# A change to a kernel

A Trainium2 kernel in Tile for eight cores. Each change is traced through the code before it is run; then its result is given, and at the end why.

## The inputs

From the reference program:

~~~python
D_MODEL = 1024
BATCH = 1
SEQ = 512
DEPTH = 2
GRID_W = 64
HEAD_DIM = 64
Q_BLOCK = 128
ROPE_THETA = 10000.0
EPS = 1e-6
A_HEADS = 8
A_KV_HEADS = 2
B_HEADS = 8
B_Q_RANK = 384
B_KV_RANK = 256
B_NOPE = 64
B_ROPE = 32
B_V = 64
C_HEADS = 16
C_WIN_ROWS = 8
C_WIN_COLS = 16
D_FF = 4 * D_MODEL
A_Q = A_HEADS * HEAD_DIM
A_KV = A_KV_HEADS * HEAD_DIM
EVEN_SPLITS = (A_Q, A_Q + A_KV, A_Q + 2 * A_KV, A_Q + 2 * A_KV + B_Q_RANK,
               A_Q + 2 * A_KV + B_Q_RANK + B_KV_RANK)
EVEN_IN = A_Q + 2 * A_KV + B_Q_RANK + B_KV_RANK + B_ROPE
MIX_WIDTH = A_HEADS * HEAD_DIM + B_HEADS * B_V
C_WIDTH = C_HEADS * HEAD_DIM
N_EVEN = (DEPTH + 1) // 2
N_ODD = DEPTH // 2
kernel_name = "hybrid_gqa_mla_natten_encoder"
_drawn_inputs = setup_float32
def setup_float32(seed: int = 0) -> dict:
    key = jax.random.key(0)
    ks = jax.random.split(key, 20)
    def w(k, shape, fan_in):
        return jax.random.normal(k, shape, jnp.float32) * (fan_in ** -0.5)
    def gain(k, shape):
        return 1.0 + 0.05 * jax.random.normal(k, shape, jnp.float32)
    return {
        "x": jax.random.normal(ks[0], (BATCH, SEQ, D_MODEL), jnp.float32),
        "norm_mix": gain(ks[1], (DEPTH, D_MODEL)),
        "ev_w_in": w(ks[2], (N_EVEN, D_MODEL, EVEN_IN), D_MODEL),
        "ev_a_q_norm": gain(ks[3], (N_EVEN, HEAD_DIM)),
        "ev_a_k_norm": gain(ks[4], (N_EVEN, HEAD_DIM)),
        "ev_b_q_norm": gain(ks[5], (N_EVEN, B_Q_RANK)),
        "ev_b_w_uq": w(ks[6], (N_EVEN, B_Q_RANK, B_HEADS * (B_NOPE + B_ROPE)), B_Q_RANK),
        "ev_b_kv_norm": gain(ks[7], (N_EVEN, B_KV_RANK)),
        "ev_b_w_ukv": w(ks[8], (N_EVEN, B_KV_RANK, B_HEADS * (B_NOPE + B_V)), B_KV_RANK),
        "ev_w_out": w(ks[9], (N_EVEN, MIX_WIDTH, D_MODEL), MIX_WIDTH),
        "od_w_qkv": w(ks[10], (N_ODD, D_MODEL, 3 * C_WIDTH), D_MODEL),
        "od_rpb": 0.1 * jax.random.normal(ks[11], (N_ODD, C_HEADS, 2 * C_WIN_ROWS - 1, 2 * C_WIN_COLS - 1), jnp.float32),
        "od_w_out": w(ks[12], (N_ODD, C_WIDTH, D_MODEL), C_WIDTH),
        "norm_ffn": gain(ks[13], (DEPTH, D_MODEL)),
        "ffn_w_up": w(ks[14], (DEPTH, D_MODEL, D_FF), D_MODEL),
        "ffn_w_down": w(ks[15], (DEPTH, D_FF, D_MODEL), D_FF),
        "final_norm": gain(ks[16], (D_MODEL,)),
    }
def setup_float32(seed=0):
    import zlib
    import numpy as np
    out = dict(_drawn_inputs(seed))
    spreads = {}
    factors = {'norm_mix': 3.628,
     'ev_a_q_norm': 8.0,
     'ev_a_k_norm': 8.0,
     'ev_b_q_norm': 8.0,
     'ev_b_kv_norm': 8.0,
     'od_rpb': 7.032}
    for name, (base, spread) in spreads.items():
        noise = np.random.default_rng([zlib.crc32(name.encode()), seed]).standard_normal(out[name].shape)
        drawn = base * np.exp(spread * noise) if base else spread * noise
        out[name] = __import__('jax').numpy.asarray(drawn.astype(out[name].dtype))
    for name, factor in factors.items():
        out[name] = (out[name] * factor).astype(out[name].dtype)
    return out
def setup_inputs():
    return {k: jnp.asarray(v).astype(jnp.bfloat16) for k, v in setup_float32(0).items()}
~~~

## The kernel

This version passes the check below.

~~~python
import numpy as np
from concourse import bass, mybir
F16 = mybir.dt.float16
BF = mybir.dt.bfloat16
F32 = mybir.dt.float32
ACTF = mybir.ActivationFunctionType
ALU = mybir.AluOpType
AX = mybir.AxisListType
ALL = ("core_a", "core_b", "hbm")
EPS = 1e-6
NEG = -30000.0
def input_shard_spec():
    return {
        "ev_b_w_uq": (None, None, ALL),
        "ev_b_w_ukv": (None, None, ALL),
        "od_rpb": (None, ALL, None, None),
        "ffn_w_up": (None, None, ALL),
        "ffn_w_down": (None, ALL, None),
    }
def _rope_tables(dim, scale):
    t = np.arange(512)
    half = dim // 2
    q = half // 2
    inv = 10000.0 ** (-np.arange(0, half, 2, dtype=np.float32) / half)
    cs, sn = [], []
    for pos in (t // 64, t % 64):
        ang = pos[:, None].astype(np.float32) * inv[None, :].astype(np.float32)
        c, s = np.cos(ang), np.sin(ang)
        cs += [c, c]
        sn += [-s, s]
    return (np.concatenate(cs, 1) * scale).astype(np.float32), (np.concatenate(sn, 1) * scale).astype(np.float32)
def _masks():
    m = np.full((3, 128, 256), NEG, np.float32)
    for k, b in enumerate((0, 1, 3)):
        for q in range(128):
            qc = 16 * b + 8 * (q // 64) + q % 8
            cs = min(max(qc - 8, 0), 48)
            for j in range(256):
                kc = 16 * b - 8 + 8 * (j // 64) + j % 8
                if 0 <= kc < 64 and cs <= kc < cs + 16:
                    m[k, q, j] = 0.0
    return m
def kernel(tc, ins, outs):
    nc = tc.nc
    out = outs[0]
    G = [list(range(8))]
    pid = nc.partition_id()
    x = ins["x"]
    w_in = ins["ev_w_in"]
    cA, sA = _rope_tables(64, 1.0)
    cB, sB = _rope_tables(32, 1.0)
    sc_b = 96.0 ** -0.5
    tabA = nc.inline_tensor(np.stack([cA, sA], 1), name="ropeA")
    tabB = nc.inline_tensor(np.stack([cB, sB], 1), name="ropeB")
    sel_np = np.zeros((128, 4, 64), np.float32)
    for r in range(8):
        for j in range(4):
            for p in range(16):
                sel_np[r * 16 + p, j, 16 * j + p] = 1.0
    cst_np = np.concatenate([np.eye(128, dtype=np.float32), sel_np.reshape(128, 256)], 1)
    cst = nc.inline_tensor(cst_np, name="cst")
    mask_d = nc.inline_tensor(_masks().astype(np.float16).transpose(1, 0, 2).copy(), name="maskt")
    from contextlib import ExitStack
    es = ExitStack()
    P = es.enter_context(tc.sbuf_pool(name="sb", bufs=1))
    W2 = es.enter_context(tc.sbuf_pool(name="wk", bufs=2))
    PS = es.enter_context(tc.psum_pool(name="ps", bufs=1))
    def psa(shape, dt=F32, name="pa"):
        return PS.tile(shape, dt, name=name, tag="a", bufs=4)
    def psb(shape, dt=F32, name="pb"):
        return PS.tile(shape, dt, name=name, tag="b", bufs=2)
    def pso(shape, dt=F32, name="po"):
        return PS.tile(shape, dt, name=name, tag="o", bufs=2)
    _n = [0]
    def sb(shape, dt, name, tag=None, bufs=None):
        return P.tile(shape, dt, name=name, tag=tag or name, **({"bufs": bufs} if bufs else {}))
    cst_sb = sb([128, 384], F32, "cst_sb")
    nc.scalar.dma_start(out=cst_sb[:], in_=cst[:, :])
    x_sb = sb([128, 4, 1024], BF, "x_sb", "xw")
    for t in range(4):
        nc.sync.dma_start(out=x_sb[:, t, :], in_=x[0, t * 128:(t + 1) * 128, :])
    gn_raw = sb([64, 128], BF, "gn_raw")
    nc.scalar.dma_start(out=gn_raw[0:16, :], in_=ins["norm_mix"].rearrange("l (k p) -> (l k) p", p=128))
    nc.scalar.dma_start(out=gn_raw[16:32, :], in_=ins["norm_ffn"].rearrange("l (k p) -> (l k) p", p=128))
    nc.scalar.dma_start(out=gn_raw[32:35, :], in_=ins["ev_b_q_norm"].rearrange("l (k p) -> (l k) p", p=128))
    nc.scalar.dma_start(out=gn_raw[35:37, :], in_=ins["ev_b_kv_norm"].rearrange("l (k p) -> (l k) p", p=128))
    wA = sb([128, 8, 192], BF, "wA")
    kv = pid // 4
    nc.sync.dma_start(out=wA[:, :, 0:64], in_=w_in[0, :, bass.ds(pid * 64, 64)].rearrange("(k p) c -> p k c", p=128))
    nc.sync.dma_start(out=wA[:, :, 64:128], in_=w_in[0, :, bass.ds(kv * 64 + 512, 64)].rearrange("(k p) c -> p k c", p=128))
    nc.sync.dma_start(out=wA[:, :, 128:192], in_=w_in[0, :, bass.ds(kv * 64 + 640, 64)].rearrange("(k p) c -> p k c", p=128))
    x_own = sb([64, 1024], BF, "x_own")
    nc.sync.dma_start(out=x_own[:], in_=x[0, bass.ds(pid * 64, 64), :])
    tA = sb([128, 4, 2, 64], F32, "tA")
    nc.scalar.dma_start(out=tA[:], in_=tabA.rearrange("(t p) a c -> p t a c", p=128))
    tB = sb([128, 4, 2, 32], F32, "tB")
    nc.scalar.dma_start(out=tB[:], in_=tabB.rearrange("(t p) a c -> p t a c", p=128))
    tBo = sb([64, 2, 32], F32, "tBo")
    nc.sync.dma_start(out=tBo[:], in_=tabB[bass.ds(pid * 64, 64), :, :])
    gqk_raw = sb([128, 2, 64], BF, "gqk_raw")
    nc.scalar.dma_start(out=gqk_raw[:, 0, :], in_=ins["ev_a_q_norm"][0:1, :].partition_broadcast(128) if False else ins["ev_a_q_norm"][0, :].partition_broadcast(128))
    nc.scalar.dma_start(out=gqk_raw[:, 1, :], in_=ins["ev_a_k_norm"][0, :].partition_broadcast(128))
    wlat = sb([128, 8, 672], BF, "wlat", "wl")
    for hh in range(2):
        nc.sync.dma_start(out=wlat[:, hh * 4:hh * 4 + 4, :], in_=w_in[0, hh * 512:(hh + 1) * 512, 768:1440].rearrange("(k p) c -> p k c", p=128))
    wuq = sb([128, 3, 96], BF, "wuq")
    nc.sync.dma_start(out=wuq[:], in_=ins["ev_b_w_uq"][0].rearrange("(k p) c -> p k c", p=128))
    wukv = sb([128, 2, 128], BF, "wukv")
    nc.sync.dma_start(out=wukv[:], in_=ins["ev_b_w_ukv"][0].rearrange("(k p) c -> p k c", p=128))
    wo0 = sb([128, 8, 1024], BF, "wo0", "wo0", 1)
    nc.sync.dma_start(out=wo0[0:64, :, :], in_=ins["ev_w_out"][0, 0:512, :].rearrange("(r f) c -> f r c", f=64))
    nc.sync.dma_start(out=wo0[64:128, :, :], in_=ins["ev_w_out"][0, 512:1024, :].rearrange("(r f) c -> f r c", f=64))
    wup, wdn = [], []
    for l in range(2):
        wup.append(sb([128, 8, 512], BF, f"wup{l}", "wl" if l else None))
        wdn.append(sb([128, 4, 1024], BF, f"wdn{l}", "xw" if l else None))
    nc.sync.dma_start(out=wup[0][:], in_=ins["ffn_w_up"][0].rearrange("(k p) c -> p k c", p=128))
    nc.sync.dma_start(out=wdn[0][:], in_=ins["ffn_w_down"][0].rearrange("(k p) c -> p k c", p=128))
    wqkv = sb([128, 8, 3, 128], BF, "wqkv")
    for i in range(3):
        nc.sync.dma_start(out=wqkv[:, :, i, :], in_=ins["od_w_qkv"][0, :, bass.ds(pid * 128 + i * 1024, 128)].rearrange("(k p) c -> p k c", p=128))
    wo1 = sb([128, 8, 1024], BF, "wo1")
    nc.sync.dma_start(out=wo1[:], in_=ins["od_w_out"][0].rearrange("(r f) c -> f r c", f=128))
    nc.sync.dma_start(out=wup[1][:], in_=ins["ffn_w_up"][1].rearrange("(k p) c -> p k c", p=128))
    nc.sync.dma_start(out=wdn[1][:], in_=ins["ffn_w_down"][1].rearrange("(k p) c -> p k c", p=128))
    gfin = sb([64, 1024], BF, "gfin")
    nc.sync.dma_start(out=gfin[:], in_=ins["final_norm"][:].partition_broadcast(64))
    msk = sb([128, 3, 256], F16, "msk")
    nc.sync.dma_start(out=msk[:], in_=mask_d[:, :, :])
    rpb_pad = nc.dram_tensor("rpb_pad", [960], BF, kind="Internal")
    nc.sync.dma_start(out=rpb_pad[16:946], in_=ins["od_rpb"][0].rearrange("h a b -> (h a b)"))
    zpad = sb([1, 16], BF, "zpad")
    nc.gpsimd.memset(zpad[:], 0.0)
    nc.sync.dma_start(out=rpb_pad[0:16].unsqueeze(0), in_=zpad[:])
    nc.sync.dma_start(out=rpb_pad[946:960].unsqueeze(0), in_=zpad[:, 0:14])
    bw = sb([128, 2, 8, 32], BF, "bw")
    rbase = rpb_pad[0:1]
    for gq in range(2):
        for rq in range(8):
            base = 16 + (7 - rq) * 31 + 7 - 8 * gq
            p0 = gq * 64 + rq * 8
            for c8 in range(8):
                src = bass.AP(rbase.tensor, rbase.offset + base - c8, [[465, 2], [31, 8], [1, 32]])
                nc.gpsimd.dma_start(out=bw[p0 + c8:p0 + c8 + 1, :, :, :], in_=src.unsqueeze(0))
    idb = sb([128, 128], BF, "idb")
    nc.vector.tensor_copy(idb[:], cst_sb[:, 0:128])
    idh = sb([128, 128], F16, "idh")
    nc.vector.tensor_copy(idh[:], cst_sb[:, 0:128])
    sel = sb([128, 4, 64], BF, "sel")
    nc.gpsimd.tensor_copy(sel[:], cst_sb[:, 128:384].rearrange("p (j c) -> p j c", j=4))
    ones = sb([128, 128], F16, "ones")
    nc.gpsimd.memset(ones[:], 1.0)
    mhalf = sb([128, 8], F32, "mhalf")
    nc.gpsimd.memset(mhalf[:], -0.5)
    pg = psa([128, 64], BF, name="pg")
    nc.tensor.transpose(pg[:, 0:37], gn_raw[0:37, :], idb[0:37, 0:37])
    gn = sb([128, 37], F32, "gn")
    nc.vector.tensor_copy(gn[:], pg[:, 0:37])
    def rsqrt_mean(ss, n, shape, name):
        t = sb(shape, F32, name + "_m")
        r = sb(shape, F32, name)
        nc.vector.tensor_scalar(t[:], ss, 1.0 / n, EPS, ALU.mult, ALU.add)
        mh = mhalf[0:shape[0], 0:1]
        nc.gpsimd.tensor_tensor(r[:], t[:], mhalf[0:shape[0], 0:shape[1]], ALU.pow)
        return r
    junk = sb([128, 1024], BF, "junk")
    ssx = sb([128, 4], F32, "ssx")
    xT = sb([128, 8, 512], F16, "xT", "hG", 2)
    for t in range(4):
        nc.scalar.activation(junk[:], x_sb[:, t, :], ACTF.Square, accum_out=ssx[:, t:t + 1])
    rsx = rsqrt_mean(ssx[:], 1024, [128, 4], "rsx")
    junko = sb([64, 1024], BF, "junko")
    sso = sb([64, 1], F32, "sso")
    nc.scalar.activation(junko[:], x_own[:], ACTF.Square, accum_out=sso[:])
    rso = rsqrt_mean(sso[:], 1024, [64, 1], "rso")
    for kt in range(8):
        px = psa([128, 512], BF, name="px")
        for t in range(4):
            nc.tensor.transpose(px[:, t * 128:(t + 1) * 128], x_sb[:, t, kt * 128:(kt + 1) * 128], idb[:])
        if kt % 2 == 0:
            nc.vector.tensor_scalar(xT[:, kt, :], px[:], gn[:, kt:kt + 1], None, ALU.mult)
        else:
            nc.scalar.activation(xT[:, kt, :], px[:], ACTF.Copy, scale=gn[:, kt:kt + 1])
    xTo = sb([128, 8, 64], F16, "xTo")
    nc.vector.tensor_copy(xTo[:], xT[:, :, bass.ds(pid * 64, 64)])
    pl0 = psa([64, 384], name="pl0")
    pl1 = psa([64, 288], name="pl1")
    for kt in range(8):
        nc.tensor.matmul(pl0[:], lhsT=xTo[:, kt, :], rhs=wlat[:, kt, 0:384], start=kt == 0, stop=kt == 7)
    for kt in range(8):
        nc.tensor.matmul(pl1[:], lhsT=xTo[:, kt, :], rhs=wlat[:, kt, 384:672], start=kt == 0, stop=kt == 7)
    ssl = sb([64, 2], F32, "ssl")
    nc.scalar.activation(junko[:, 0:384], pl0[:], ACTF.Square, scale=rso[:], accum_out=ssl[:, 0:1])
    nc.scalar.activation(junko[:, 0:256], pl1[:, 0:256], ACTF.Square, scale=rso[:], accum_out=ssl[:, 1:2])
    tl = sb([64, 2], F32, "tl")
    nc.vector.tensor_scalar(tl[:, 0:1], ssl[:, 0:1], 1.0 / 384, EPS, ALU.mult, ALU.add)
    nc.vector.tensor_scalar(tl[:, 1:2], ssl[:, 1:2], 1.0 / 256, EPS, ALU.mult, ALU.add)
    rl = sb([64, 2], F32, "rl")
    nc.gpsimd.tensor_tensor(rl[:], tl[:], mhalf[0:64, 0:2], ALU.pow)
    nc.vector.tensor_scalar(rl[:], rl[:], rso[:], None, ALU.mult)
    lat = sb([64, 736], F16, "lat")
    nc.scalar.activation(lat[:, 0:384], pl0[:], ACTF.Copy, scale=rl[:, 0:1])
    nc.vector.tensor_scalar(lat[:, 384:640], pl1[:, 0:256], rl[:, 1:2], None, ALU.mult)
    nc.gpsimd.memset(lat[:, 640:704], 0.0)
    krz = sb([64, 32], F32, "krz")
    nc.vector.tensor_scalar(krz[:], pl1[:, 256:288], rso[:], None, ALU.mult)
    def rope(dst, src, tc_, ts_, eng, tmp1, tmp2, nax, q):
        eng.tensor_tensor(tmp1, src, tc_, ALU.mult)
        for h in range(2):
            eng.tensor_tensor(
                tmp2[..., :, h, :], src[..., :, 1 - h, :], ts_[..., :, h, :], ALU.mult)
        eng.tensor_tensor(dst, tmp1, tmp2, ALU.add)
    v4 = lambda ap: ap.rearrange("p (a h c) -> p a h c", a=2, h=2)
    kt1 = sb([64, 32], F32, "kt1")
    kt2 = sb([64, 32], F32, "kt2")
    rope(v4(lat[:, 704:736]), v4(krz[:]), v4(tBo[:, 0, :]), v4(tBo[:, 1, :]), nc.vector, v4(kt1[:]), v4(kt2[:]), 2, 8)
    plt = psa([128, 6, 64], F16, name="plt")
    for i in range(5):
        nc.tensor.transpose(plt[:, i, :], lat[:, i * 128:(i + 1) * 128], idh[0:64, 0:64])
    nc.tensor.transpose(plt[0:96, 5, :], lat[:, 640:736], idh[0:64, 0:64])
    latT = sb([128, 6, 64], F16, "latT")
    nc.vector.tensor_tensor(latT[:, 0:5, :], plt[:, 0:5, :], gn[:, 32:37].unsqueeze(2).broadcast_to([128, 5, 64]), ALU.mult)
    nc.gpsimd.memset(latT[96:128, 5, :], 0.0)
    nc.vector.tensor_copy(latT[0:96, 5, :], plt[0:96, 5, :])
    latG = sb([128, 6, 8, 64], F16, "latG")
    def exch(dst, src, **kw):
        with tc.collective(replica_groups=G, shared_outs=[dst], sems=1) as cc:
            (r,) = cc.sems
            n = cc.remote_dma_broadcast_einops(dst, src, remote_sem=r, **kw)
            cc.wait_inc(r, n, acquire=[dst])
    exch(latG[:], latT[:], repeat="R p k t -> S p k R t")
    zA = sb([128, 4, 128], F32, "zA")
    VA = sb([128, 4, 128], F16, "VA")
    VB = sb([128, 4, 128], F16, "VB")
    nc.gpsimd.memset(VA[:, :, 64:128], 1.0)
    nc.gpsimd.memset(VB[:, :, 0:64], 1.0)
    for t in range(4):
        pz = psa([128, 192], name="pz")
        for kt in range(8):
            nc.tensor.matmul(pz[:], lhsT=xT[:, kt, t * 128:(t + 1) * 128], rhs=wA[:, kt, :], start=kt == 0, stop=kt == 7)
        nc.scalar.activation(zA[:, t, :], pz[:, 0:128], ACTF.Copy, scale=rsx[:, t:t + 1])
        nc.vector.tensor_scalar(VA[:, t, 0:64], pz[:, 128:192], rsx[:, t:t + 1], None, ALU.mult)
    zsq = sb([128, 4, 128], F32, "zsq", "sq2")
    nc.gpsimd.tensor_tensor(zsq[:], zA[:], zA[:], ALU.mult)
    ssA = sb([128, 8], F32, "ssA")
    nc.vector.tensor_reduce(ssA[:], zsq[:].rearrange("p t (h c) -> p (t h) c", h=2), AX.X, ALU.add)
    rsA = rsqrt_mean(ssA[:], 64, [128, 8], "rsA")
    CA = sb([128, 4, 2, 64], F32, "CA")
    SA = sb([128, 4, 2, 64], F32, "SA")
    gqk = sb([128, 2, 64], F32, "gqk")
    nc.gpsimd.tensor_scalar(gqk[:, 0, :], gqk_raw[:, 0, :], 0.125, None, ALU.mult)
    nc.gpsimd.tensor_copy(gqk[:, 1, :], gqk_raw[:, 1, :])
    for h in range(2):
        nc.gpsimd.tensor_tensor(CA[:, :, h, :], tA[:, :, 0, :], gqk[:, h, :].unsqueeze(1).broadcast_to([128, 4, 64]), ALU.mult)
        for a in range(2):
            for u in range(2):
                o0 = a * 32 + u * 16
                o1 = a * 32 + (1 - u) * 16
                nc.gpsimd.tensor_tensor(SA[:, :, h, o0:o0 + 16], tA[:, :, 1, o0:o0 + 16],
                                        gqk[:, h, o1:o1 + 16].unsqueeze(1).broadcast_to([128, 4, 16]), ALU.mult)
    ra1 = sb([128, 4, 2, 64], F32, "ra1", "u2")
    ra2 = sb([128, 4, 2, 64], F32, "ra2", "sq2")
    nc.vector.tensor_tensor(ra1[:].rearrange("p t h c -> p (t h c)"), zA[:].rearrange("p t c -> p (t c)"), CA[:].rearrange("p t h c -> p (t h c)"), ALU.mult)
    va = lambda ap: ap.rearrange("p (n u c) -> p n u c", u=2, c=16)
    z5 = va(zA[:].rearrange("p t c -> p (t c)"))
    s5 = va(SA[:].rearrange("p t h c -> p (t h c)"))
    r5 = va(ra2[:].rearrange("p t h c -> p (t h c)"))
    for u in range(2):
        nc.gpsimd.tensor_tensor(r5[:, :, u, :], z5[:, :, 1 - u, :], s5[:, :, u, :], ALU.mult)
    nc.vector.tensor_tensor(ra1[:], ra1[:], ra2[:], ALU.add)
    qkA = sb([128, 4, 2, 64], F16, "qkA")
    nc.vector.tensor_tensor(qkA[:].rearrange("p t h c -> p (t h) c"), ra1[:].rearrange("p t h c -> p (t h) c"),
                            rsA[:].unsqueeze(2).broadcast_to([128, 8, 64]), ALU.mult)
    qkTA = sb([128, 2, 512], F16, "qkTA")
    nc.gpsimd.memset(qkTA[64:128, :, :], 0.0)
    for h in range(2):
        pt = psa([64, 512], F16, name="pt")
        for t in range(4):
            nc.tensor.transpose(pt[:, t * 128:(t + 1) * 128], qkA[:, t, h, :], idh[:])
        (nc.vector.tensor_copy if h == 0 else nc.scalar.copy)(qkTA[0:64, h, :], pt[:])
    oT0 = sb([128, 512], F16, "oT0")
    def finish_head(OT, orow, oview, inview, name):
        srow = 64 - orow
        rc = W2.tile([128, 512], F32, name="rc", tag="rc")
        nc.vector.reciprocal(rc[orow:orow + 64, :], OT[srow:srow + 64, :])
        nc.vector.tensor_tensor(oview, inview(OT[orow:orow + 64, :]), inview(rc[orow:orow + 64, :]), ALU.mult)
    def attn(qT, kT, V, orow, name):
        OT = pso([128, 512], name="OT")
        for t in range(4):
            q = qT[:, t * 128:(t + 1) * 128]
            S = psa([128, 512], name="S")
            nc.tensor.matmul(S[:], lhsT=q, rhs=kT, start=True, stop=True)
            m = W2.tile([128, 1], F32, name="m", tag="m", bufs=4)
            nc.vector.tensor_reduce(m[:], S[:], AX.X, ALU.max, negate=True)
            dg = W2.tile([128, 128], F16, name="dg", tag="dg", bufs=4)
            nc.vector.tensor_scalar(dg[:], idh[:], m[:], None, ALU.mult)
            ST = psb([128, 4, 128], name="ST")
            nc.tensor.matmul(ST[:], lhsT=ones[:], rhs=dg[:].unsqueeze(1).broadcast_to([128, 4, 128]), start=True, stop=False)
            for kt in range(4):
                nc.tensor.matmul(ST[:, kt, :], lhsT=kT[:, kt * 128:(kt + 1) * 128], rhs=q, start=False, stop=kt == 3)
            pT = W2.tile([128, 4, 128], F16, name="pT", tag="pT", bufs=3)
            nc.scalar.activation(pT[:], ST[:], ACTF.Exp)
            for kt in range(4):
                nc.tensor.matmul(OT[:, t * 128:(t + 1) * 128], lhsT=V[:, kt, :], rhs=pT[:, kt, :], start=kt == 0, stop=kt == 3)
        finish_head(OT, orow, oT0[orow:orow + 64, :], lambda a: a, name)
    attn(qkTA[:, 0, :], qkTA[:, 1, :], VA, 0, "A")
    qTB = sb([96, 512], F16, "qTB")
    kTB = sb([96, 512], F16, "kTB")
    pq = psa([64, 512], name="pq")
    for kt in range(3):
        nc.tensor.matmul(pq[:], lhsT=wuq[:, kt, 0:64], rhs=latG[:, kt, :, :], start=kt == 0, stop=kt == 2)
    nc.scalar.activation(qTB[0:64, :], pq[:], ACTF.Copy, scale=sc_b)
    pk = psa([64, 512], name="pk")
    for kt in range(2):
        nc.tensor.matmul(pk[:], lhsT=wukv[:, kt, 0:64], rhs=latG[:, 3 + kt, :, :], start=kt == 0, stop=kt == 1)
    nc.vector.tensor_copy(kTB[0:64, :], pk[:])
    nc.gpsimd.tensor_copy(kTB[64:96, :].rearrange("p (r t) -> p r t", r=8), latG[64:96, 5, :, :])
    pqr = psa([128, 4, 32], name="pqr")
    pv = psa([128, 4, 64], name="pv")
    for t in range(4):
        for kt in range(3):
            nc.tensor.matmul(pqr[:, t, :], lhsT=latG[:, kt, 2 * t:2 * t + 2, :].rearrange("p r t -> p (r t)"), rhs=wuq[:, kt, 64:96], start=kt == 0, stop=kt == 2)
    for t in range(4):
        for kt in range(2):
            nc.tensor.matmul(pv[:, t, :], lhsT=latG[:, 3 + kt, 2 * t:2 * t + 2, :].rearrange("p r t -> p (r t)"), rhs=wukv[:, kt, 64:128], start=kt == 0, stop=kt == 1)
    nc.scalar.copy(VB[:, :, 64:128], pv[:])
    qrz = sb([128, 4, 32], F32, "qrz")
    nc.scalar.activation(qrz[:], pqr[:], ACTF.Copy, scale=sc_b)
    qr1 = sb([128, 4, 32], F32, "qr1")
    qr2 = sb([128, 4, 32], F32, "qr2")
    qrh = sb([128, 4, 96], F16, "qrh")
    nc.gpsimd.memset(qrh[:], 0.0)
    nc.vector.tensor_tensor(qr1[:], qrz[:], tB[:, :, 0, :], ALU.mult)
    for a in range(2):
        for u in range(2):
            o0 = a * 16 + u * 8
            o1 = a * 16 + (1 - u) * 8
            nc.vector.tensor_tensor(qr2[:, :, o0:o0 + 8], qrz[:, :, o1:o1 + 8], tB[:, :, 1, o0:o0 + 8], ALU.mult)
    nc.vector.tensor_tensor(qrh[:, :, 64:96], qr1[:], qr2[:], ALU.add)
    ptq = psa([96, 512], F16, name="ptq")
    for t in range(4):
        nc.tensor.transpose(ptq[:, t * 128:(t + 1) * 128], qrh[:, t, :], idh[:])
    nc.vector.tensor_copy(qTB[64:96, :], ptq[64:96, :])
    attn(qTB[:], kTB[:], VB, 64, "B")
    def oproj(oT, wo, res, l):
        oG = sb([128, 8, 64], F16, f"oG{l}", "oG", 1)
        exch(oG[:], oT[:].rearrange("f (s t) -> f s t", s=8), rearrange="R f S t -> S f R t")
        h = sb([64, 1024], F32, f"h{l}a", "h", 2)
        for hf in range(2):
            ph = psa([64, 512], name="ph")
            for r in range(8):
                nc.tensor.matmul(ph[:], lhsT=oG[:, r, :], rhs=wo[:, r, hf * 512:(hf + 1) * 512], start=r == 0, stop=r == 7)
            nc.vector.tensor_tensor(h[:, hf * 512:(hf + 1) * 512], ph[:], res[:, hf * 512:(hf + 1) * 512], ALU.add)
        return h
    def gather_T(hh, g0, name):
        ph = psa([128, 8, 64], F16, name="phT")
        hT = sb([128, 8, 64], F16, name + "T", "hT", 2)
        for kt in range(8):
            nc.tensor.transpose(ph[:, kt, :], hh[:, kt * 128:(kt + 1) * 128], idh[0:64, 0:64])
        nc.vector.tensor_tensor(hT[:], ph[:], gn[:, g0:g0 + 8].unsqueeze(2).broadcast_to([128, 8, 64]), ALU.mult)
        hG = sb([128, 8, 8, 64], F16, name + "G", "hG", 2)
        exch(hG[:], hT[:], repeat="R p k t -> S p k R t")
        return hG
    def ffn(h, l):
        h16 = sb([64, 1024], F16, f"h16_{l}", "h16", 1)
        nc.scalar.copy(h16[:], h[:])
        hG = gather_T(h16, 16 + 8 * l, f"f{l}")
        ssf = sb([64, 1], F32, f"ssf{l}")
        nc.scalar.activation(junko[:], h[:], ACTF.Square, accum_out=ssf[:])
        r2 = sb([64, 1], F32, f"r2{l}")
        nc.vector.tensor_scalar(r2[:], ssf[:], 1.0 / 1024, EPS, ALU.mult, ALU.add)
        nc.vector.reciprocal(r2[:], r2[:])
        u2 = sb([128, 4, 512], BF, f"u2_{l}", "u2", 1)
        for m in range(4):
            pu = psa([128, 512], name="pu")
            for kt in range(8):
                nc.tensor.matmul(pu[:], lhsT=wup[l][:, kt, m * 128:(m + 1) * 128], rhs=hG[:, kt, :, :], start=kt == 0, stop=kt == 7)
            ur = W2.tile([128, 512], F16, name="ur", tag="ur")
            nc.scalar.activation(ur[:].rearrange("p (j r t) -> p r j t", j=4, r=8), pu[:].rearrange("p (r j t) -> p r j t", r=8, j=4), ACTF.Relu)
            nc.vector.tensor_tensor(u2[:, m, :], ur[:], ur[:], ALU.mult)
        hn = sb([64, 1024], F32, f"h{l}b", "h", 2)
        for hf in range(2):
            y = sb([128, 4, 512], BF, f"y{l}{hf}", "y", 2)
            for j in range(4):
                py = psa([128, 512], name="py")
                for m in range(4):
                    nc.tensor.matmul(py[:], lhsT=u2[:, m, j * 128:(j + 1) * 128], rhs=wdn[l][:, m, hf * 512:(hf + 1) * 512], start=m == 0, stop=m == 3)
                if j % 2 == 0:
                    nc.vector.tensor_copy(y[:, j, :], py[:])
                else:
                    nc.scalar.copy(y[:, j, :], py[:])
            yG = sb([128, 4, 512], BF, f"yG{l}{hf}", "yG", 2)
            exch(yG[:], y[:], rearrange="R (S p) j c -> S (R p) j c")
            pr = psa([64, 512], name="pr")
            for j in range(4):
                nc.tensor.matmul(pr[:], lhsT=sel[:, j, :], rhs=yG[:, j, :], start=j == 0, stop=j == 3)
            nc.vector.scalar_tensor_tensor(hn[:, hf * 512:(hf + 1) * 512], pr[:], r2[:], h[:, hf * 512:(hf + 1) * 512], ALU.mult, ALU.add)
        return hn
    h = oproj(oT0, wo0, x_own, 0)
    h = ffn(h, 0)
    ss1 = sb([64, 1], F32, "ss1")
    nc.scalar.activation(junko[:], h[:], ACTF.Square, accum_out=ss1[:])
    rs1 = rsqrt_mean(ss1[:], 1024, [64, 1], "rs1")
    hn1 = sb([64, 1024], F16, "hn1", "h16", 1)
    nc.vector.tensor_scalar(hn1[:], h[:], rs1[:], None, ALU.mult)
    hG1 = gather_T(hn1, 8, "c")
    bm = sb([128, 2, 3, 256], F16, "bm")
    for hd in range(2):
        for k in range(3):
            nc.gpsimd.tensor_tensor(bm[:, hd, k, :].rearrange("p (g r c) -> p g r c", g=4, r=8),
                                    bw[:, hd, :, :].rearrange("p r (g c) -> p g r c", g=4),
                                    msk[:, k, :].rearrange("p (g r c) -> p g r c", g=4, r=8), ALU.add)
    qT1 = sb([128, 512], F16, "qT1")
    kT1 = [sb([128, 640], F16, f"kT1{hd}") for hd in range(2)]
    for hd in range(2):
        nc.gpsimd.memset(kT1[hd][:], 0.0)
    vT1 = sb([128, 640], F16, "vT1")
    nc.gpsimd.memset(vT1[:, 0:64], 0.0)
    nc.gpsimd.memset(vT1[:, 576:640], 0.0)
    V1 = [sb([128, 5, 128], F16, f"V1{hd}") for hd in range(2)]
    for hd in range(2):
        nc.gpsimd.memset(V1[hd][:, :, 64 - 64 * hd:128 - 64 * hd], 1.0)
    grc = lambda ap: ap.rearrange("p (g r c) -> p r g c", g=8, r=8)
    rgc = lambda ap: ap.rearrange("p (r g c) -> p r g c", r=8, g=8)
    for i in range(3):
        pp = psa([128, 512], name="pp")
        for kt in range(8):
            nc.tensor.matmul(pp[:], lhsT=wqkv[:, kt, i, :], rhs=hG1[:, kt, :, :], start=kt == 0, stop=kt == 7)
        if i == 0:
            nc.scalar.activation(grc(qT1[:]), rgc(pp[:]), ACTF.Copy, scale=0.125)
        elif i == 1:
            nc.vector.tensor_copy(grc(kT1[0][0:64, 64:576]), rgc(pp[0:64, :]))
            nc.vector.tensor_copy(grc(kT1[1][64:128, 64:576]), rgc(pp[64:128, :]))
        else:
            nc.scalar.copy(grc(vT1[:, 64:576]), rgc(pp[:]))
    pvt = psa([128, 5, 128], F16, name="pvt")
    for t in range(5):
        nc.tensor.transpose(pvt[:, t, :], vT1[:, t * 128:(t + 1) * 128], idh[:])
    nc.scalar.copy(V1[0][:, :, 0:64], pvt[:, :, 0:64])
    nc.vector.tensor_copy(V1[1][:, :, 64:128], pvt[:, :, 64:128])
    oT1 = sb([128, 512], F16, "oT1")
    OTs = [pso([128, 512], name="OT") for _ in range(2)]
    for b in range(4):
        k = (0, 1, 1, 2)[b]
        S = psa([128, 2, 256], name="S1")
        for hd in range(2):
            hs = slice(hd * 64, hd * 64 + 64)
            nc.tensor.matmul(S[:, hd, :], lhsT=idh[:], rhs=bm[:, hd, k, :], start=True, stop=False)
            nc.tensor.matmul(S[:, hd, :], lhsT=qT1[:, b * 128:(b + 1) * 128], rhs=kT1[hd][:, b * 128:b * 128 + 256], start=False, stop=True)
        m = W2.tile([128, 2], F32, name="m1", tag="m1", bufs=4)
        nc.vector.tensor_reduce(m[:], S[:], AX.X, ALU.max, negate=True)
        ST = psb([128, 2, 2, 128], name="ST1")
        for hd in range(2):
            hs = slice(hd * 64, hd * 64 + 64)
            dg = W2.tile([128, 128], F16, name="dg", tag="dg", bufs=4)
            nc.vector.tensor_scalar(dg[:], idh[:], m[:, hd:hd + 1], None, ALU.mult)
            nc.tensor.matmul(ST[:, hd], lhsT=ones[:], rhs=dg[:].unsqueeze(1).broadcast_to([128, 2, 128]), start=True, stop=False)
            for kt in range(2):
                nc.tensor.matmul(ST[:, hd, kt, :], lhsT=bm[:, hd, k, kt * 128:(kt + 1) * 128], rhs=idh[:], start=False, stop=False)
                nc.tensor.matmul(ST[:, hd, kt, :], lhsT=kT1[hd][:, (b + kt) * 128:(b + kt + 1) * 128], rhs=qT1[:, b * 128:(b + 1) * 128], start=False, stop=kt == 1)
        pT = W2.tile([128, 2, 2, 128], F16, name="pT1", tag="pT1", bufs=3)
        nc.scalar.activation(pT[:], ST[:], ACTF.Exp)
        for hd in range(2):
            for kt in range(2):
                nc.tensor.matmul(OTs[hd][:, b * 128:(b + 1) * 128], lhsT=V1[hd][:, b + kt, :], rhs=pT[:, hd, kt, :], start=kt == 0, stop=kt == 1)
    for hd in range(2):
        finish_head(OTs[hd], hd * 64, rgc(oT1[hd * 64:hd * 64 + 64, :]), grc, "C")
    h = oproj(oT1, wo1, h, 1)
    h = ffn(h, 1)
    ssz = sb([64, 1], F32, "ssz")
    nc.scalar.activation(junko[:], h[:], ACTF.Square, accum_out=ssz[:])
    rsz = rsqrt_mean(ssz[:], 1024, [64, 1], "rsz")
    yo = sb([64, 1024], BF, "yo")
    nc.vector.scalar_tensor_tensor(yo[:], h[:], rsz[:], gfin[:], ALU.mult, ALU.mult)
    yG = sb([64, 8, 1024], BF, "yGo", "wo0", 1)
    exch(yG[:], yo[:], repeat="R p c -> S p R c")
    nc.sync.dma_start(out=out[0].rearrange("(r p) c -> p r c", r=8), in_=yG[:])
    es.close()
~~~

## The check

Each version is built for the chip and then run in the instruction-level simulator with its race detector on. The run must end, and the outputs must be finite and agree with the reference within bounds. A version can fail by a data race, a semaphore race, a deadlock, NaN or inf, wrong values, a read of memory that it has not written, or a refusal by the build. The simulator fills memory that was never written with NaN and refuses most reads of bytes that still belong to an earlier tile. Tile gives a tile its slot at its first write; tiles of one tag take their slots in the order in which the code first writes them, while other ready work may be reordered; a deadlock over slots is found when the kernel is built.

## Change 1, to the kernel above

~~~diff
--- before.py
+++ after.py
@@ -127,21 +127,21 @@
     nc.sync.dma_start(out=gfin[:], in_=ins["final_norm"][:].partition_broadcast(64))
     msk = sb([128, 3, 256], F16, "msk")
     nc.sync.dma_start(out=msk[:], in_=mask_d[:, :, :])
-    rpb_pad = nc.dram_tensor("rpb_pad", [960], BF, kind="Internal")
-    nc.sync.dma_start(out=rpb_pad[16:946], in_=ins["od_rpb"][0].rearrange("h a b -> (h a b)"))
-    zpad = sb([1, 16], BF, "zpad")
+    rpb_pad = nc.dram_tensor("rpb_pad", [1056], BF, kind="Internal")
+    zpad = sb([1, 64], BF, "zpad")
     nc.gpsimd.memset(zpad[:], 0.0)
-    nc.sync.dma_start(out=rpb_pad[0:16].unsqueeze(0), in_=zpad[:])
-    nc.sync.dma_start(out=rpb_pad[946:960].unsqueeze(0), in_=zpad[:, 0:14])
-    bw = sb([128, 2, 8, 32], BF, "bw")
+    for lo, hi in ((0, 16), (481, 512), (977, 1041), (1041, 1056)):
+        nc.sync.dma_start(out=rpb_pad[lo:hi].unsqueeze(0), in_=zpad[:, 0:hi - lo])
+    for hd in range(2):
+        nc.sync.dma_start(out=rpb_pad[16 + 496 * hd:481 + 496 * hd], in_=ins["od_rpb"][0, hd].rearrange("a b -> (a b)"))
+    bw = sb([128, 24, 32], BF, "bw")
     rbase = rpb_pad[0:1]
     for gq in range(2):
         for rq in range(8):
             base = 16 + (7 - rq) * 31 + 7 - 8 * gq
             p0 = gq * 64 + rq * 8
-            for c8 in range(8):
-                src = bass.AP(rbase.tensor, rbase.offset + base - c8, [[465, 2], [31, 8], [1, 32]])
-                nc.gpsimd.dma_start(out=bw[p0 + c8:p0 + c8 + 1, :, :, :], in_=src.unsqueeze(0))
+            src = bass.AP(rbase.tensor, rbase.offset + base, [[-1, 8], [31, 24], [1, 32]])
+            nc.sync.dma_start(out=bw[p0:p0 + 8, :, :], in_=src)
     idb = sb([128, 128], BF, "idb")
     nc.vector.tensor_copy(idb[:], cst_sb[:, 0:128])
     idh = sb([128, 128], F16, "idh")
@@ -408,7 +408,7 @@
     for hd in range(2):
         for k in range(3):
             nc.gpsimd.tensor_tensor(bm[:, hd, k, :].rearrange("p (g r c) -> p g r c", g=4, r=8),
-                                    bw[:, hd, :, :].rearrange("p r (g c) -> p g r c", g=4),
+                                    bw[:, hd * 16:hd * 16 + 8, :].rearrange("p r (g c) -> p g r c", g=4),
                                     msk[:, k, :].rearrange("p (g r c) -> p g r c", g=4, r=8), ALU.add)
     qT1 = sb([128, 512], F16, "qT1")
     kT1 = [sb([128, 640], F16, f"kT1{hd}") for hd in range(2)]
~~~

### Trace

1. The hunks, in order.
 - `rpb_pad` grows from 960 to 1056 BF16 elements.
 - `zpad` grows from `[1, 16]` to `[1, 64]`.
 - Four zero fills and two per-head copies replace two zero fills and one copy, all on `nc.sync`.
 - `bw` changes from `[128, 2, 8, 32]` to `[128, 24, 32]`.
 - The inner `c8` loop of one-partition `nc.gpsimd` DMAs becomes one eight-partition `nc.sync` DMA per `(gq, rq)`, with source `[[-1, 8], [31, 24], [1, 32]]`.
 - The `bm` addition reads `bw[:, hd * 16:hd * 16 + 8, :]`.
 - No PSUM bank, pool tag or hand-written semaphore is touched.

2. Coverage of `rpb_pad`. Each core's `od_rpb` is sharded on its head axis by `(None, ALL, None, None)`, so 16 heads over 8 cores leave two, and `[0, hd]` is `[15, 31]`, 465 elements. `rpb_pad[16 + 496 * hd:481 + 496 * hd]` is 16..480 for head 0 and 512..976 for head 1, each 465 long. The fills are 0..15, 481..511, 977..1040 and 1041..1055, with lengths 16, 31, 64 and 15. Together with the copies they tile 0..1055 with no gap and no overlap. The longest fill takes `zpad[:, 0:64]`, the whole tile, which `memset` writes just before. No two of the six DMAs write the same element, so their order among themselves does not matter.

3. Do the new reads stay inside the tensor? The first trip is gq=0, rq=0: `base` = 16 + 217 + 7 = 240. The lowest element is 240 - 7 = 233 and the highest is 240 + 23*31 + 31 = 984. A middle trip, gq=0, rq=4: `base` = 16 + 93 + 7 = 116, range 109..860. The last trip, gq=1, rq=7: `base` = 16 + 0 + 7 - 8 = 15, range 8..759. The extremes over all trips are 8 and 984, inside 0..1055, and 977..984 is zero-filled. Nothing unwritten is fetched.

4. Does the merged partition axis match the removed loop? Formerly partition `p0 + c8` was loaded from `base - c8`. Now destination `bw[p0:p0 + 8, :, :]` has partition i loaded from `base - 1*i`. For i = 7 in the first trip that is 233, the same start as the old `c8 = 7`. The 16 trips have `p0` = 0, 8, ..., 56 and 64, ..., 120, so all 128 partitions are written and none twice.

5. Does the row axis of 24 reach the second head? Row j starts at `base - i + 31*j`. Head 1's shift is 496 = 16*31, so rows 16..23 are head 1's rows 0..7, exactly the slice `hd * 16:hd * 16 + 8` for `hd = 1`, that is 16:24. For `hd = 0` it is 0:8. Rows 8..15 are loaded but not used. The head spacing and the slice agree.

6. Values. Query column is 16b + 8gq + c8 and key column is 16b - 8 + w, so the bias column is kc - qc + 15 = w + 7 - 8gq - c8, which is what `base` adds. The bias row is r - rq + 7, in 0..14. Columns that leave 0..30 spill into a neighbouring row, or into padding at an end. Can that content reach the result? `_masks` keeps 0.0 only for `cs <= kc < cs + 16`; since `cs` lies within 15 columns of the query and the window contains the query, kept keys have |kc - qc| at most 15 and the column stays in 0..30. All spilled positions carry -30000. Some spilled positions now hold zeros where the other head's data stood; both are small finite numbers beside NEG. Exp removes them either way.

7. Operand rules of the new DMA. It issues from sync, BF16 to BF16, with no cast and no accumulate, so the plain HWDGE path allows it. The SBUF side takes its eight partitions from dim 0, and its later dims stay in the row of 768 elements. Source rows overlap because the step is -1 against runs of 32; the Trainium skill's DMA page lets a source repeat elements and forbids that only on a destination. The last dim is contiguous, so there are 8*24 = 192 runs of 64 bytes, far from 65,535 per engine. Is the negative DRAM step accepted? The Trainium skill does not say for DRAM; the addresses it yields were all in range in step 3. No line refuses it, though it remains the one form not used before.

8. Ordering. The 16 loads read DRAM that six DMAs wrote, and being on the same queue is no order by itself: the skill's DMA page says a DMA reading an earlier DMA's output must wait on its completion semaphore. All accesses name the same `rpb_pad` tensor, through `rbase.tensor`, so Tile's access history yields the dependency and emits the wait. Could a tracker that ignored the sign of the step miss an edge? For gq=1, rq=7 the unsigned start is 15, still within the 0..15 fill; for starts such as 240 the true low end 233 stays in head 0's copy. Trip gq=1, rq=6 has base 46 and low end 39, again head 0. Every edge exists even then.

9. Queue neighbours. The loads moved behind `wdn[1]` and `wup[1]` on sync, which need slots `xw` and `wl` freed by the transposes of `x_sb` and the matmuls on `wlat`. Does either need `bw`? `bw` is read only by the `bm` additions in layer 1, so there is no cycle. The `rpb_pad` writes were already on sync, and Pool loses 128 DMAs that waited on them. `bm` on gpsimd still waits for `bw` through the tile.

10. The `bm` operand: `"p r (g c) -> p g r c"` on `[128, 8, 32]` gives steps 8, 32, 1 within a row of 768, four dims as before. Both inputs are SBUF at partition 0, legal on Pool. `bw` grows by 512 bytes per partition and `zpad` by 96. The tiles sum to roughly 203,000 bytes of about 212,992 usable, clear of the limit.

11. Weighing. No fault was found in bounds, values, coverage or ordering. The riskiest new access is the source with dim `[-1, 8]`: its correctness is closed by `base` ranging from 15 to 240 with fills at 0..15 and 977..1055. The remaining doubt is a builder refusal of the negative step, which no line supports. The forecast is a pass.

Verdict before the run: it passes the check (chance of passing: 83 in 100).

### Result

The version was refused by the build.

~~~text
ValueError: I-174: neuron-cc cannot compile the DMA traced at kernel.py:166. Its source access pattern on rpb_pad is [[-1, 8], [31, 24], [1, 32]] ([step, count] in elements, after Bass reshaped it to match the other side), starting at element 240. Dim 0 has a step of -1, and only a later dim may step backwards through DRAM. Issue one DMA for each step of dim 0, or copy in forward order and reorder afterwards (a matmul with a flipped identity reverses the partitions of finite values).
~~~

## Trying a fix

The message refuses the source access pattern of the `bw` load: its dim 0 is `[-1, 8]`, starting at element 240, which is `base` = 16 + 217 + 7 of the trip gq=0, rq=0. The line `src = bass.AP(rbase.tensor, rbase.offset + base, [[-1, 8], [31, 24], [1, 32]])` set it off, by turning the removed `c8` loop into a backward partition step. All 16 trips use that form. The destination must keep partitions in dim 0, so the step cannot move to a later dim. A repair has to make partition i read `base - i` with a forward step. Eight DRAM copies of `rpb_pad`, copy i shifted up by i, give this and keep the eight-partition loads; a loop over `c8` would restore 128 DMAs.

~~~diff
--- before.py
+++ after.py
@@ -136,10 +136,13 @@
         nc.sync.dma_start(out=rpb_pad[16 + 496 * hd:481 + 496 * hd], in_=ins["od_rpb"][0, hd].rearrange("a b -> (a b)"))
     bw = sb([128, 24, 32], BF, "bw")
-    rbase = rpb_pad[0:1]
+    rpb_sh = nc.dram_tensor("rpb_sh", [8576], BF, kind="Internal")
+    for c8 in range(8):
+        nc.sync.dma_start(out=rpb_sh[1073 * c8:1073 * c8 + 1056], in_=rpb_pad[0:1056])
+    rbase = rpb_sh[0:1]
     for gq in range(2):
         for rq in range(8):
             base = 16 + (7 - rq) * 31 + 7 - 8 * gq
             p0 = gq * 64 + rq * 8
-            src = bass.AP(rbase.tensor, rbase.offset + base, [[-1, 8], [31, 24], [1, 32]])
+            src = bass.AP(rbase.tensor, rbase.offset + base, [[1072, 8], [31, 24], [1, 32]])
             nc.sync.dma_start(out=bw[p0:p0 + 8, :, :], in_=src)
     idb = sb([128, 128], BF, "idb")
~~~

Copy i starts at 1073*i, so element 1072*i + n holds `rpb_pad[n - i]`, and the load's dim 0 now steps forward by 1072. Reads use n from 15 to 984, while copy i fills n from i to i + 1055, so no gap is read. The last copy ends before 8567 and the highest read is 8488, inside 8576. SBUF does not grow. The new risk is the longer DRAM chain, which Tile must order through `rpb_sh`; a pass is likely. Chance of passing: 88 in 100.

The patched version passed the check.

The run confirms that the build accepts the forward-stepping loads and that the outputs agree; the patched version was not run on a chip. The patch cures the fault for the check, keeps the 16 merged loads and gives up loading straight from `rpb_pad`, adding eight copies. "A repair has to make partition i read `base - i` with a forward step" is too strong: the message also allows one DMA per step, or a later reordering.

## Why change 1 failed

The deciding rule comes from the build's message: dim 0 of a DMA's source access pattern may not step backwards through DRAM, and only a later dim may. The kernel before the change met it because the descent was Python arithmetic: each start was `base - c8` in a one-partition DMA, and the pattern `[[465, 2], [31, 8], [1, 32]]` had only positive steps. The change moved the descent into the pattern's outermost dim, which is also the dim that walks the eight partitions of `bw`.

On a chip. The build refuses this version, so no program exists and nothing reaches a chip.

The trace in hindsight. Step 7 went wrong. It asked "Is the negative DRAM step accepted?" and answered with "the addresses it yields were all in range in step 3" and "No line refuses it". Range does not show that a pattern compiles, and a refusal not yet met does not show that a form is allowed. The same step's "so the plain HWDGE path allows it" was also too quick: having no cast and no accumulate does not settle the access pattern. Step 11 then set the builder refusal aside as a doubt "which no line supports".

The printed code gave a warning: the removed loop put `- c8` into the offset and never used a negative step, so nothing that had passed vouched for the merged form. The trace did name the right access as the riskiest.

The bounds in step 3, the coverage in step 2 and the bias column in step 6 hold. The patched version relies on all three: it reads the same table values through shifted copies, and its outputs passed.

To carry over. When a change folds a descending Python offset into a DMA's access pattern, check the sign of dim 0's step on the DRAM source as its own legality question. In-range addresses do not answer it.
